# A change to a kernel

A Trainium2 kernel in Tile. Each change is traced through the code before it is run; then its result is given, and at the end why.

## The inputs

From the reference program:

~~~python
D_MODEL = 1024
BATCH = 1
SEQ = 1024
DEPTH = 1
N_META = 16
GRID_W = 64
HEAD_DIM = 128
N_Q_HEADS = 8
N_KV_HEADS = 2
Q_GROUP = N_Q_HEADS // N_KV_HEADS
Q_WIDTH = N_Q_HEADS * HEAD_DIM
KV_WIDTH = N_KV_HEADS * HEAD_DIM
RNN_WIDTH = D_MODEL
RNN_BLOCKS = 8
RNN_BLOCK = RNN_WIDTH // RNN_BLOCKS
CONV_W = 4
CONV_PAD_L = CONV_W // 2
CONV_PAD_R = CONV_W - 1 - CONV_PAD_L
RG_C = 8.0
ROPE_THETA = 10000.0
ROPE_AXIS_DIM = HEAD_DIM // 2
ROPE_PAIRS = ROPE_AXIS_DIM // 2
Q_BLOCK = 128
D_FF = ((8 * D_MODEL + 3 * 256 - 1) // (3 * 256)) * 256
IN_WIDTH = Q_WIDTH + 2 * KV_WIDTH + 2 * RNN_WIDTH + 2 * D_MODEL
EPS = 1e-6
kernel_name = 'hybrid_rglru_axial_gqa_encoder_block'
_drawn_inputs = setup_inputs
def setup_inputs(seed: int = 0) -> dict:
    key = jax.random.key(seed)
    ks = jax.random.split(key, 20)
    f32 = jnp.float32
    def nrm(k, shape, fan_in):
        return jax.random.normal(k, shape, f32) * (fan_in ** -0.5)
    x = jax.random.normal(ks[0], (BATCH, SEQ, D_MODEL), f32)
    meta_tokens = jax.random.normal(ks[1], (N_META, D_MODEL), f32)
    norm1_g = 1.0 + 0.05 * jax.random.normal(ks[2], (DEPTH, D_MODEL), f32)
    w_in = nrm(ks[3], (DEPTH, D_MODEL, IN_WIDTH), D_MODEL)
    conv_w = nrm(ks[4], (DEPTH, CONV_W, RNN_WIDTH), CONV_W)
    conv_b = 0.02 * jax.random.normal(ks[5], (DEPTH, RNN_WIDTH), f32)
    rg_wa = nrm(ks[6], (DEPTH, 2, RNN_BLOCKS, RNN_BLOCK, RNN_BLOCK), RNN_BLOCK)
    rg_ba = 0.02 * jax.random.normal(ks[7], (DEPTH, 2, RNN_WIDTH), f32)
    rg_wx = nrm(ks[8], (DEPTH, 2, RNN_BLOCKS, RNN_BLOCK, RNN_BLOCK), RNN_BLOCK)
    rg_bx = 0.02 * jax.random.normal(ks[9], (DEPTH, 2, RNN_WIDTH), f32)
    a_c = jax.random.uniform(ks[10], (DEPTH, 2, RNN_WIDTH), f32, 0.9, 0.999)
    s = a_c ** (1.0 / RG_C)
    rg_lambda = jnp.log(s) - jnp.log1p(-s)
    q_norm_g = 1.0 + 0.05 * jax.random.normal(ks[11], (DEPTH, HEAD_DIM), f32)
    k_norm_g = 1.0 + 0.05 * jax.random.normal(ks[12], (DEPTH, HEAD_DIM), f32)
    w_out = nrm(ks[13], (DEPTH, D_MODEL, D_MODEL), D_MODEL)
    norm2_g = 1.0 + 0.05 * jax.random.normal(ks[14], (DEPTH, D_MODEL), f32)
    w_ffn_in = nrm(ks[15], (DEPTH, D_MODEL, 2 * D_FF), D_MODEL)
    w_ffn_out = nrm(ks[16], (DEPTH, D_FF, D_MODEL), D_FF)
    return {'x': x, 'meta_tokens': meta_tokens, 'norm1_g': norm1_g, 'w_in': w_in,
            'conv_w': conv_w, 'conv_b': conv_b, 'rg_wa': rg_wa, 'rg_ba': rg_ba,
            'rg_wx': rg_wx, 'rg_bx': rg_bx, 'rg_lambda': rg_lambda,
            'q_norm_g': q_norm_g, 'k_norm_g': k_norm_g, 'w_out': w_out,
            'norm2_g': norm2_g, 'w_ffn_in': w_ffn_in, 'w_ffn_out': w_ffn_out}
def setup_inputs(seed=0):
    import zlib
    import numpy as np
    out = dict(_drawn_inputs(seed))
    spreads = {}
    factors = {'meta_tokens': 2.69, 'rg_ba': 41.979, 'rg_bx': 27.751, 'q_norm_g': 8.0, 'k_norm_g': 8.0}
    for name, (base, spread) in spreads.items():
        noise = np.random.default_rng([zlib.crc32(name.encode()), seed]).standard_normal(out[name].shape)
        drawn = base * np.exp(spread * noise) if base else spread * noise
        out[name] = __import__('jax').numpy.asarray(drawn.astype(out[name].dtype))
    for name, factor in factors.items():
        out[name] = (out[name] * factor).astype(out[name].dtype)
    return out
~~~

## The kernel

This version passes the check below. Parts that the changes do not touch are left out, as marked.

~~~python
import math
from itertools import chain
from contextlib import ExitStack, nullcontext
import concourse.bass as bass
import concourse.tile as tile
from concourse import mybir
from concourse._compat import with_exitstack
F32 = mybir.dt.float32
F32R = mybir.dt.float32r
F16 = mybir.dt.float16
BF16 = mybir.dt.bfloat16
AF = mybir.ActivationFunctionType
ALU = mybir.AluOpType
AX = mybir.AxisListType
ENG = mybir.EngineType
PSUM = bass.MemoryType.PSUM
D = 1024
T = 1024
NM = 16
NK = T + NM
HD = 128
NH = 8
NKV = 2
NB = 8
DFF = 2816
NF = DFF // 128
EPS = 1e-6
C0 = NM + 512
PG = 4 * C0
KC = 348
KLO = T + 128
KPAIR = KLO + T
COL_Q, COL_K, COL_XR, COL_GR, COL_GA, COL_GM = 0, 1024, 1536, 2560, 3584, 4608
N_PAGES = 15
N_T4 = 12
N_T2 = 10
N_EARLY = 4
KEEP = 5
# ... lines 39 to 63 left out
):
    nc = tc.nc
    V, S, G, PE, SP = nc.vector, nc.scalar, nc.gpsimd, nc.tensor, nc.sync
# ... lines 67 to 72 left out
    dram = ctx.enter_context(tc.tile_pool(name="dram", bufs=1, space=bass.MemoryType.DRAM))
    const = ctx.enter_context(tc.tile_pool(name="const", bufs=1))
    pages = ctx.enter_context(tc.tile_pool(name="pages", bufs=N_PAGES))
    small = ctx.enter_context(tc.tile_pool(name="small", bufs=4))
    rawp = ctx.enter_context(tc.tile_pool(name="rawp", bufs=3))
    small.tile([128, 24], F32, bufs=1, name="shift")
    def page(shape, dtype, name):
        return pages.tile(shape, dtype, tag="pg", name=name)
    def raw_tile(shape):
        return rawp.tile(shape, F32, tag="raw", name="raw")
    def f32(ap):
        return ap.bitcast(F32)
    def split(src, hi, lo, eng=None, behind=(None, None)):
        with tc.issue_after(behind[0].ins) if behind[0] else nullcontext():
            S.activation(out=hi, in_=src, func=AF.Copy)
        with tc.issue_after(behind[1].ins) if behind[1] else nullcontext():
            return (eng or V).tensor_tensor(out=lo, in0=src, in1=f32(hi), op=ALU.subtract)
    def mm3(ps, terms):
        n = len(terms)
        for k, (lh, ll, rh, rl) in enumerate(terms):
            PE.matmul(out=ps, lhsT=lh, rhs=rh, start=(k == 0), stop=False)
            PE.matmul(out=ps, lhsT=lh, rhs=rl, start=False, stop=False)
            PE.matmul(out=ps, lhsT=ll, rhs=rh, start=False, stop=(k == n - 1))
    ident = const.tile([128, 128], F32, name="ident")
    SP.dma_start(out=ident, in_=ident_in)
    ones = const.tile([1, 128], F32, name="ones")
    V.memset(ones, 1.0)
    mask = const.tile([1, 3 * KC - NK], F32, name="mask")
    V.memset(mask, -1e30)
    q_d = [dram.tile([HD, T], F32, name=f"q_d{h}") for h in range(NH)]
    rm_d = [dram.tile([128, T], F32, name=f"rm_d{b}") for b in range(NB)]
    mix_d = dram.tile([KEEP, 128, T], F32, name="mix_d")
    eps = const.tile([128, 1], F32, name="eps")
    V.memset(eps, EPS)
    def rstd_steps(sq_sum, n, count, tag, out, scale=1.0):
        k = sq_sum.shape[1]
        v, sd, r, e = (small.tile([128, 4], F32, tag=tag + nm, name=tag + nm)[:n, :k] for nm in ("v", "s", "r", "e"))
        S.activation(out=sd, in_=sq_sum, func=AF.Sqrt, scale=1.0 / count, bias=eps[:n])
        V.tensor_scalar(out=v, in0=sq_sum, scalar1=-0.5 * scale / count, scalar2=-0.5 * scale * EPS, op0=ALU.mult, op1=ALU.add)
        yield
        V.reciprocal(out=r, in_=sd)
        if k == 1:
            V.tensor_scalar(out=e, in0=r, scalar1=r, scalar2=v, op0=ALU.mult, op1=ALU.mult)
            V.tensor_scalar(out=e, in0=e, scalar1=1.5 * scale, scalar2=r, op0=ALU.add, op1=ALU.mult)
        else:
            V.tensor_tensor(out=e, in0=r, in1=r, op=ALU.mult)
            V.tensor_tensor(out=e, in0=e, in1=v, op=ALU.mult)
            V.scalar_tensor_tensor(out=e, in0=e, scalar=1.5 * scale, in1=r, op0=ALU.add, op1=ALU.mult)
        out.append(e)
        yield
    def rstd(*a):
        out = []
        for _ in rstd_steps(*a[:4], out, *a[4:]):
            pass
        return out[0]
    def norm_rows(rows, n, gain, y):
        ss = small.tile([128, 1], F32, name="ss")
        S.activation(out=y, in_=rows, func=AF.Square, accum_out=ss[:n])
        r = rstd(ss[:n], n, D, "n")
        V.scalar_tensor_tensor(out=y, in0=rows, scalar=r, in1=gain[:n], op0=ALU.mult, op1=ALU.mult)
    def real(c):
        return NM if c == 0 else 0
    kv_pool = tc.tile_pool(name="kv", bufs=1)
    kvp = kv_pool.__enter__()
    kT = kvp.tile([128, 2, NKV, NK], F32R, name="kT")
    vt = kvp.tile([128, 9, 2, NKV * HD], F16, name="vt")
    undo = kvp.tile([128, 1], F32, name="undo")
    X = [[[None, None], [None, None]], [[None, None], [None, None]]]
    for hl in range(2):
        for kh in range(2):
            X[hl][kh][0] = page([128, 4, C0], F32R, f"xn{hl}{kh}0")
            X[hl][kh][1] = page([128, 4, 512], F32R, f"xn{hl}{kh}1")
    def xs(hl, kk, c, a, b):
        return X[hl][kk // 4][c][:, kk % 4, a:b]
    psp = tc.tile_pool(name="ps0", bufs=1, space=PSUM)
    ps0 = psp.__enter__()
    def bank0(name):
        tag, bufs = ("bs", 4) if name in ("xT", "gate", "qTps") else ("bk", 4)
        return ps0.tile([128, 512], F32, tag=tag, bufs=bufs, name=name)
    bank0("gate")
    def load_block(col, eng=None, later=None):
        raw = raw_tile([128, 8, 128])
        SP.dma_start(out=raw, in_=w_in[:, col:col + 128].rearrange("(k p) c -> p k c", p=128))
        w = page([128, 2, 8, 128], F32R, "wblk")
        if later is None:
            split(raw, w[:, 0], w[:, 1], eng)
        else:
            later.append(lambda: split(raw, w[:, 0], w[:, 1], eng))
        return w
    def feat_project(ps, w, c, a, b):
        mm3(ps, [(w[:, 0, kk], w[:, 1, kk], xs(0, kk, c, a, b), xs(1, kk, c, a, b)) for kk in range(8)])
    REAL = [(0, NM, C0, 0), (1, 0, 512, 512)]
    ALL = [(0, 0, C0 // 2, 0), (0, C0 // 2, C0, C0 // 2), (1, 0, 512, C0)]
    def project(name, w, chunks):
        for c, a, e, o in chunks:
            ps = bank0(name)
            feat_project(ps[:, 0:e - a], w, c, a, e)
            yield ps[:, 0:e - a], o, e - a
    p1a_pool = tc.tile_pool(name="p1a", bufs=2)
    pa = p1a_pool.__enter__()
    g1b = pa.tile([128, D], F32, bufs=1, name="g1b")
    qgb = pa.tile([128, HD], F32, bufs=1, name="qgb")
    kgb = pa.tile([128, HD], F32, bufs=1, name="kgb")
    rope = page([128, 2, 8, HD], F32, "rope")
    cosT, sinT = rope[:, 0], rope[:, 1]
    vm = pa.tile([128, NKV * HD], F32, bufs=1, name="vm")
    xt = {}
    slots = []
    def load_x(t):
        if not slots:
            p = page([128, 2, D], F32, "xp")
            slots.extend([p[:, 0], p[:, 1]])
        d = slots.pop(0)
        if t == "m":
            xt[t] = d[:NM]
            SP.dma_start(out=xt[t], in_=meta_tokens)
        else:
            xt[t] = d
            SP.dma_start(out=d, in_=x[128 * t:128 * t + 128])
    def load_raw(col, j):
        raw = raw_tile([128, 2, 512])
        SP.dma_start(out=raw, in_=w_in[256 * j:256 * j + 256, col:col + 512].rearrange("(k p) c -> p k c", p=128))
        return raw
    def split_group(raw):
        w = page([128, 2, 2, 512], F32R, "wgrp")
        split(raw, w[:, :, 0], w[:, :, 1])
        return w
    def load_group(col):
        return [split_group(load_raw(col, j)) for j in range(4)]
    def norm1_steps(t, ys):
        ys[t] = y = pa.tile([128, D], F32, name="y")
        rows = xt.pop(t)
        ss = small.tile([128, 1], F32, name="ss")
        S.activation(out=y, in_=rows, func=AF.Square, accum_out=ss)
# ... lines 207 to 212 left out
        V.scalar_tensor_tensor(out=y, in0=rows, scalar=r[0], in1=g1b, op0=ALU.mult, op1=ALU.mult)
        yield
    def norm1_rows(t):
        y = pa.tile([128, D], F32, name="y")
        n = NM if t == "m" else 128
        norm_rows(xt.pop(t), n, g1b, y[:n])
        return t, y
    def norm1_T(t, y):
        for _ in norm1_T_steps(t, y):
            pass
    def norm1_T_steps(t, y):
        n, c, o = (NM, 0, 0) if t == "m" else (128, t // 4, real(t // 4) + 128 * (t % 4))
        src = []
        for kh in range(2):
            ps = bank0("xT")
            for k in range(4):
                PE.transpose(out=ps[:, n * k:n * k + n], in_=y[:n, 512 * kh + 128 * k:512 * kh + 128 * k + 128], identity=ident[:n, :n])
            src.append(ps[:, 0:4 * n].rearrange("p (k t) -> p k t", k=4))
        yield
        for kh in range(2):
            split(src[kh], X[0][kh][c][:, :, o:o + n], X[1][kh][c][:, :, o:o + n])
        yield
    def nat_project(ps, w, c, o, js=range(4)):
        for j in js:
            for k in range(2):
                kk = 2 * j + k
                lh, ll = xs(0, kk, c, o, o + 128), xs(1, kk, c, o, o + 128)
                PE.matmul(out=ps, lhsT=lh, rhs=w[j][:, k, 0], start=(kk == 0), stop=False)
                PE.matmul(out=ps, lhsT=lh, rhs=w[j][:, k, 1], start=False, stop=False)
                PE.matmul(out=ps, lhsT=ll, rhs=w[j][:, k, 0], start=False, stop=(kk == 7))
    def swap_terms(dst, src, sn, nh):
        s4 = src.rearrange("p h (a f i) -> p h a f i", a=2, f=2)
        d4 = dst.rearrange("p h (a f i) -> p h a f i", a=2, f=2)
        n4 = sn.rearrange("p (a f i) -> p a f i", a=2, f=2)
        for f in range(2):
            V.tensor_tensor(
                out=d4[:, :, :, f], in0=s4[:, :, :, 1 - f],
                in1=n4[:, :, f].unsqueeze(1).to_broadcast([128, nh, 2, 32]), op=ALU.mult,
            )
    def head_norm_rope(ps, n, nh, gain, t, scale):
        src = ps.rearrange("p (h d) -> p h d", h=nh)
        sq = pa.tile([128, HD], F32, name="sq")
        ss = small.tile([128, 4], F32, name="hs")
        for h in range(nh):
            S.activation(out=sq[:n], in_=src[:, h], func=AF.Square, accum_out=ss[:n, h:h + 1])
        r = rstd(ss[:n, :nh], n, HD, "h", scale)
        qn = pa.tile([128, 4, HD], F32, bufs=3, name="qn")
        for h in range(nh):
# ... lines 261 to 263 left out
        qs = pa.tile([128, 4, HD], F32, name="qs")
        swap_terms(qs[:, :nh], qn[:, :nh], sinT[:, t], nh)
        V.tensor_tensor(out=qn[:, :nh], in0=qn[:, :nh], in1=cosT[:, t].unsqueeze(1).to_broadcast([128, nh, HD]), op=ALU.mult)
        V.tensor_tensor(out=qn[:, :nh], in0=qn[:, :nh], in1=qs[:, :nh], op=ALU.add)
        return qn
    def emit_kv(t, w, ps=None):
        c, o, n = (0, 0, NM) if t == "m" else (t // 4, real(t // 4) + 128 * (t % 4), 128)
        if ps is None:
            ps = bank0("kvps")
            nat_project(ps, w, c, o)
        if t == "m":
            S.activation(out=vm[:NM], in_=ps[:NM, 256:512], func=AF.Copy)
        else:
            S.activation(out=vf[:, t], in_=ps[:, 256:512], func=AF.Copy)
        return head_norm_rope(ps[:n, 0:256], n, NKV, kgb, t, 1.0)
    def emit_kT(t, kn):
        n, o = (NM, T) if t == "m" else (128, 128 * t)
        ps = bank0("kTps")
        for h in range(NKV):
            PE.transpose(out=ps[:, n * h:n * h + n], in_=kn[:n, h], identity=ident[:n, :n])
        split(ps[:, 0:NKV * n].rearrange("p (h t) -> p h t", h=NKV), kT[:, 0, :, o:o + n], kT[:, 1, :, o:o + n])
    def emit_q(t, w):
        ps = bank0("qps")
        nat_project(ps, w, t // 4, real(t // 4) + 128 * (t % 4))
        return head_norm_rope(ps, 128, 4, qgb, t, HD ** -0.5)
    def emit_qT(t, g, qn):
        ps = bank0("qTps")
        for h in range(4):
            PE.transpose(out=ps[:, 128 * h:128 * h + 128], in_=qn[:, h], identity=ident)
        st = pa.tile([128, 4, 128], F32, name="qst")
        S.activation(out=st, in_=ps.rearrange("p (h t) -> p h t", h=4), func=AF.Copy)
        for h in range(4):
            SP.dma_start(out=q_d[4 * g + h][:, 128 * t:128 * t + 128], in_=st[:, h])
    warm = small.tile([128, 1], F32, bufs=1, name="warm")
    V.memset(warm, 1.0)
    S.activation(out=warm, in_=warm, func=AF.Sqrt)
    ys = {}
    load_x(0)
    SP.dma_start(out=g1b, in_=norm1_g.to_broadcast([128, D]))
# ... lines 303 to 306 left out
    def run(g, n=99):
        for _ in range(n):
            if next(g, g) is g:
                break
    with tc.manual_schedule(engines={ENG.PE, ENG.DVE, ENG.Activation}):
        kvs = [bank0("kvps") for _ in range(2)]
        def kv_part(t, *js):
            nat_project(kvs[t], wkv, 0, NM + 128 * t, js)
# ... lines 315 to 338 left out
    SP.dma_start(out=kgb, in_=k_norm_g.to_broadcast([128, HD]))
    SP.dma_start(out=cosT, in_=cos_in)
    SP.dma_start(out=sinT, in_=sin_in)
    SP.dma_start(out=qgb, in_=q_norm_g.to_broadcast([128, HD]))
    vf = pa.tile([128, 8, NKV * HD], F32, bufs=1, name="vf")
    ready = []
    def flush(lag):
        while len(ready) > lag:
            fn, *a = ready.pop(0)
            fn(*a)
    for t in list(range(8)) + ["m"]:
        if t != "m" and 2 <= t + 2 < 7:
            load_x(t + 3)
# ... lines 352 to 358 left out
    rows = pa.tile([88, 128], F32, bufs=1, name="rows")
    SP.dma_start(out=rows[0:16], in_=rg_ba[0].rearrange("r (b c) -> (r b) c", c=128))
    SP.dma_start(out=rows[16:32], in_=rg_bx[0].rearrange("r (b c) -> (r b) c", c=128))
    SP.dma_start(out=rows[32:48], in_=rg_lambda[0].rearrange("r (b c) -> (r b) c", c=128))
    SP.dma_start(out=rows[48:80], in_=conv_w[0].rearrange("j (b c) -> (j b) c", c=128))
    SP.dma_start(out=rows[80:88], in_=conv_b.rearrange("o (b c) -> (o b) c", c=128))
    cst = const.tile([128, 88], F32, name="cst")
    cL = const.tile([128, 16], F32, name="cL")
    ncL = const.tile([128, 16], F32, name="ncL")
    def emit_consts():
        ps = bank0("cps")
        PE.transpose(out=ps[:, 0:88], in_=rows, identity=ident[:88, :88])
        V.tensor_copy(out=cst, in_=ps[:, 0:88])
        lam = cst[:, 32:48]
        ng = const.tile([128, 16], F32, name="ng")
        z = const.tile([128, 16], F32, name="z")
        w = const.tile([128, 16], F32, name="lw")
        w2 = const.tile([128, 16], F32, name="lw2")
        acc = const.tile([128, 16], F32, name="lacc")
        V.tensor_scalar(out=ng, in0=lam, scalar1=-1.0, scalar2=None, op0=ALU.mult)
        V.tensor_tensor(out=z, in0=lam, in1=ng, op=ALU.min)
        S.activation(out=z, in_=z, func=AF.Exp)
        V.tensor_scalar(out=w, in0=z, scalar1=2.0, scalar2=None, op0=ALU.add)
        V.reciprocal(out=w, in_=w)
        V.tensor_tensor(out=w, in0=w, in1=z, op=ALU.mult)
        V.tensor_tensor(out=w2, in0=w, in1=w, op=ALU.mult)
        V.tensor_scalar(out=acc, in0=w2, scalar1=1.0 / 17, scalar2=1.0 / 15, op0=ALU.mult, op1=ALU.add)
# ... lines 386 to 388 left out
        V.tensor_tensor(out=acc, in0=acc, in1=w, op=ALU.mult)
        V.tensor_scalar(out=ng, in0=ng, scalar1=0.0, scalar2=None, op0=ALU.max)
        V.scalar_tensor_tensor(out=acc, in0=acc, scalar=2.0, in1=ng, op0=ALU.mult, op1=ALU.add)
        V.tensor_scalar(out=cL, in0=acc, scalar1=8.0, scalar2=None, op0=ALU.mult)
        V.tensor_scalar(out=ncL, in0=acc, scalar1=-8.0, scalar2=None, op0=ALU.mult)
    def emit_v():
        mx = small.tile([128, 2], F32, bufs=1, name="mx")
        V.memset(mx, 0.0)
        V.tensor_reduce(out=mx[:, 0:1], in_=vf, axis=AX.XY, op=ALU.max, apply_absolute_value=True)
        V.tensor_reduce(out=mx[:NM, 1:2], in_=vm[:NM], axis=AX.X, op=ALU.max, apply_absolute_value=True)
        m1 = small.tile([128, 1], F32, bufs=1, name="m1")
        V.tensor_tensor(out=m1, in0=mx[:, 0:1], in1=mx[:, 1:2], op=ALU.max)
        ma = small.tile([128, 1], F32, bufs=1, name="ma")
        G.partition_all_reduce(ma, m1, 128, bass.bass_isa.ReduceOp.absmax)
        V.tensor_scalar(out=ma, in0=ma, scalar1=1e-30, scalar2=None, op0=ALU.max)
        V.tensor_scalar(out=undo, in0=ma, scalar1=2.0 ** -29, scalar2=None, op0=ALU.mult)
        V.tensor_scalar(out=m1, in0=ma, scalar1=2.0 ** -14, scalar2=None, op0=ALU.mult)
        vsc = small.tile([128, 1], F32, bufs=1, name="vsc")
        V.reciprocal(out=vsc, in_=m1)
        V.memset(vt[:, 8], 0.0)
        S.activation(out=vt[:, 0:8, 0], in_=vf, func=AF.Copy, scale=vsc)
        V.scalar_tensor_tensor(out=vt[:, 0:8, 1], in0=vf, scalar=vsc, in1=vt[:, 0:8, 0], op0=ALU.mult, op1=ALU.subtract)
        for p in (0, 32):
            S.activation(out=vt[p:p + NM, 8, 0], in_=vm[:NM], func=AF.Copy, scale=vsc[:NM])
        V.scalar_tensor_tensor(out=vt[64:64 + NM, 8, 0], in0=vm[:NM], scalar=vsc[:NM], in1=vt[:NM, 8, 0], op0=ALU.mult, op1=ALU.subtract)
    for g in range(2):
# ... lines 415 to 420 left out
    emit_consts()
    cols = [c + 128 * b for b in range(NB) for c in (COL_XR, COL_GM, COL_GR)] + [COL_GA, COL_GA + 128]
    loaded = []
    def next_block():
        while cols and len(loaded) < 3:
            loaded.append(load_block(cols.pop(0)))
        return loaded.pop(0)
    xr0 = list(project("xr", next_block(), ALL))
    flush(0)
    p1a_pool.__exit__(None, None, None)
    p1b_pool = tc.tile_pool(name="p1b", bufs=1, reuse_waits="tile")
    pb = p1b_pool.__enter__()
    def load_gates(b):
        raw = pb.tile([128, 2, 2, 128], F32, name="graw")
        SP.dma_start(out=raw[:, :, 0], in_=rg_wa[0][:, b].rearrange("r c d -> c r d"))
        SP.dma_start(out=raw[:, :, 1], in_=rg_wx[0][:, b].rearrange("r c d -> c r d"))
        w = pb.tile([128, 2, 2, 2, 128], F32R, name="gw")
        split(raw, w[:, 0], w[:, 1])
        return w
    def xr_project(b, parts):
        xp = pb.tile([128, NK + 3], F32, name="xrp")
        G.memset(xp[:, 0:2], 0.0)
        G.memset(xp[:, NK + 2:NK + 3], 0.0)
        for ps, o, n in parts:
            S.activation(out=xp[:, 2 + o:2 + o + n], in_=ps, func=AF.Copy)
        xc = pb.tile([128, NK], F32, bufs=2, name="xc")
        S.activation(out=xc, in_=xp[:, 0:NK], func=AF.Identity, scale=cst[:, 48 + b:49 + b], bias=cst[:, 80 + b:81 + b])
        for j in range(1, 4):
            V.scalar_tensor_tensor(
                out=xc, in0=xp[:, j:j + NK], scalar=cst[:, 48 + 8 * j + b:49 + 8 * j + b], in1=xc, op0=ALU.mult, op1=ALU.add,
            )
        xh = pb.tile([128, 2, NK], F32R, name="xch")
        split(xc, xh[:, 0], xh[:, 1])
        return xc, xh
    def gm_project(b, w):
        sg = pb.tile([128, T], F32, name="sg")
        for ps, o, n in project("gm", w, REAL):
            S.activation(out=sg[:, o:o + n], in_=ps, func=AF.Sigmoid)
        return sg
    def gr_project(b, w, sg, tg):
        for ps, o, n in project("gr", w, REAL):
            t = tg[:, o:o + n]
            S.activation(out=t, in_=ps, func=AF.Square)
            V.tensor_scalar(out=t, in0=t, scalar1=0.044715, scalar2=1.0, op0=ALU.mult, op1=ALU.add)
            V.tensor_tensor(out=t, in0=t, in1=ps, op=ALU.mult)
            S.activation(out=t, in_=t, func=AF.Tanh, scale=math.sqrt(2.0 / math.pi))
            V.scalar_tensor_tensor(out=t, in0=t, scalar=1.0, in1=ps, op0=ALU.add, op1=ALU.mult)
            V.scalar_tensor_tensor(out=t, in0=t, scalar=0.5, in1=sg[:, o:o + n], op0=ALU.mult, op1=ALU.mult)
            yield
    def gates(b, gw, xh):
        ri = []
        for r in range(2):
            p = page([128, 2, NK], F32, "ri")
            ri.append(p)
            for kind in range(2):
                wh, wl = gw[:, 0, r, kind], gw[:, 1, r, kind]
                bias = cst[:, 16 * kind + 8 * r + b:16 * kind + 8 * r + b + 1]
                for c, a, e, o in ALL if r == 0 else REAL:
                    ps = bank0("gate")[:, 0:e - a]
                    a = o if r == 0 else NM + o
                    e = a + ps.shape[1]
                    mm3(ps, [(wh, wl, xh[:, 0, a:e], xh[:, 1, a:e])])
                    S.activation(out=p[:, kind, a:e], in_=ps, func=AF.Sigmoid, bias=bias)
        return ri
    def decays(b, ri, xc):
        aa = page([128, 2, NK], F32, "aa")
        for r in range(2):
            p = ri[r]
            lo = 0 if r == 0 else NM
            rr, ii = p[:, 0, lo:NK], p[:, 1, lo:NK]
            a1, a2 = aa[:, r, lo:NK], pb.tile([128, NK], F32, name="a2")[:, lo:NK]
            cc = slice(8 * r + b, 8 * r + b + 1)
            S.activation(out=a1, in_=rr, func=AF.Exp, scale=ncL[:, cc])
            S.activation(out=a2, in_=a1, func=AF.Square)
            S.activation(out=rr, in_=rr, func=AF.Tanh, scale=cL[:, cc])
            V.scalar_tensor_tensor(out=rr, in0=a2, scalar=1.0, in1=rr, op0=ALU.add, op1=ALU.mult)
            V.tensor_tensor(out=ii, in0=ii, in1=xc[:, lo:NK], op=ALU.mult)
        return aa
    def scans(b, ri, aa, tg):
        for r in range(2):
            rr = ri[r][:, 0, (0 if r == 0 else NM):NK]
            S.activation(out=rr, in_=rr, func=AF.Sqrt)
        for r in range(2):
            p = ri[r]
            lo = 0 if r == 0 else NM
            rr, ii, a1 = p[:, 0, lo:NK], p[:, 1, lo:NK], aa[:, r, lo:NK]
            V.tensor_tensor(out=ii, in0=ii, in1=rr, op=ALU.mult)
            if r:
                rr, ii, a1 = rr[:, ::-1], ii[:, ::-1], a1[:, ::-1]
            V.tensor_tensor_scan(out=rr, data0=a1, data1=ii, initial=0.0, op0=ALU.mult, op1=ALU.add)
        hf, hb = ri[0][:, 0, NM:NK], ri[1][:, 0, NM:NK]
        V.tensor_tensor(out=hf, in0=hf, in1=hb, op=ALU.add)
        V.tensor_tensor(out=hf, in0=hf, in1=tg, op=ALU.mult)
        SP.dma_start(out=rm_d[b], in_=hf)
    def load_head(h, later=None):
        raw = raw_tile([128, T])
        SP.dma_start(out=raw, in_=q_d[h])
        q = page([128, 2, T], F32R, "qh")
        if later is None:
            split(raw, q[:, 0], q[:, 1], G)
        else:
            later.append(lambda: split(raw, q[:, 0], q[:, 1], G))
        return q
    gw = load_gates(0)
    conv = xr_project(0, xr0)
    for b in range(NB):
        sg = gm_project(b, next_block())
        tg = pb.tile([128, T], F32, name="tg")
        gr = gr_project(b, next_block(), sg, tg)
        next(gr)
        if b + 1 == NB:
            q = load_head(0)
        ri = gates(b, gw, conv[1])
        w = next_block()
        if b + 1 < NB:
            gw = load_gates(b + 1)
        next(gr)
        aa = decays(b, ri, conv[0])
        if b + 1 < NB:
            conv = xr_project(b + 1, project("xr", w, ALL))
        scans(b, ri, aa, tg)
    def gate(dst, ps):
        S.activation(out=dst, in_=ps, func=AF.Tanh, scale=0.5)
        G.tensor_scalar(out=dst, in0=dst, scalar1=1.0, scalar2=undo, op0=ALU.add, op1=ALU.mult)
    ga0 = page([128, 2, T], F32, "gar")
    SP.dma_start(out=ga0[:, 1], in_=rm_d[0])
    w_ga = next_block()
    for ps, o, n in project("ga", w, REAL[:1]):
        gate(ga0[:, 0, o:o + n], ps)
    p1b_pool.__exit__(None, None, None)
    psp.__exit__(None, None, None)
    p2_pool = tc.tile_pool(name="p2", bufs=2, reuse_waits="tile")
    p2 = p2_pool.__enter__()
    psp = tc.tile_pool(name="ps2", bufs=1, space=PSUM, reuse_waits="tile")
    ps2 = psp.__enter__()
    def fill_bank(name):
        return ps2.tile([128, 512], F32, tag="fill", bufs=2, name=name)
    SB = [ps2.tile([128, 3, 512], F32, name=f"S{i}") for i in range(2)]
    PP = [p2.tile([128, KPAIR], F16, bufs=1, name=f"PP{i}") for i in range(4)]
    for p in PP:
        G.memset(p[:, T:KLO], 0.0)
    n_tile = [0]
    copies, maxima = [], []
    PT = {}
    def emit_scores(h, i, q):
        kv = h // 4
        n = n_tile[0]
        n_tile[0] += 1
        s = SB[n % 2]
        pair = PP[n % 4]
        if n < 2:
            PE.matmul(out=s[:, 2, NK - 2 * KC:KC], lhsT=ones, rhs=mask, start=True, stop=True)
        for j in range(3):
            a, e = KC * j, min(KC * j + KC, NK)
            qs = slice(128 * i, 128 * i + 128)
            mm3(s[:, j, 0:e - a], [(q[:, 0, qs], q[:, 1, qs], kT[:, 0, kv, a:e], kT[:, 1, kv, a:e])])
        nm = small.tile([128, 1], F32, name="nm")
        maxima.append(V.tensor_reduce(out=nm, in_=s[:, :, 0:KC], axis=AX.XY, op=ALU.max, negate=True))
        p = p2.tile([128, 3, KC], F32, name="p")
        den = small.tile([128, 1], F32, name="den")
        S.activation(out=p, in_=s[:, :, 0:KC], func=AF.Exp, bias=nm, accum_out=den)
        r = small.tile([128, 1], F32, name="pr")
        V.tensor_scalar(out=den, in0=den, scalar1=2.0 ** -14, scalar2=None, op0=ALU.mult)
        V.reciprocal(out=r, in_=den)
        pf = p.rearrange("p j k -> p (j k)")[:, 0:NK]
        S.activation(out=pair[:, 0:NK], in_=pf, func=AF.Copy, scale=r)
        copies.append(S.activation(out=pair[:, T + 64:T + 64 + NM], in_=pf[:, T:NK], func=AF.Copy, scale=r))
        for a, e, o in ((0, T, KLO), (T, NK, T + 32)):
            V.scalar_tensor_tensor(out=pair[:, o:o + e - a], in0=pf[:, a:e], scalar=r, in1=pair[:, a:e], op0=ALU.mult, op1=ALU.subtract)
        if i % 2 == 0:
            PT[h, i // 2] = p2.tile([128, 17, 256], F16, name="PT")
        SP.dma_start_transpose(
            out=PT[h, i // 2][:, :, 128 * (i % 2):128 * (i % 2) + 128], in_=pair,
        )
    def emit_pv(h, u, gar):
        kv = h // 4
        pt = PT.pop((h, u))
        ps = fill_bank("pv")[:, 0:256]
        vs = slice(HD * kv, HD * kv + HD)
        terms = [(j, 0, j) for j in range(9)] + [(j, 0, 9 + j) for j in range(8)] + [(j, 1, j) for j in range(8)]
        for n, (j, hl, m) in enumerate(terms):
            PE.matmul(out=ps, lhsT=vt[:, j, hl, vs], rhs=pt[:, m], start=(n == 0), stop=(n == len(terms) - 1))
        c = slice(256 * u, 256 * u + 256)
        V.tensor_tensor(out=gar[:, 0, c], in0=gar[:, 0, c], in1=ps, op=ALU.mult)
        G.tensor_tensor(out=gar[:, 1, c], in0=gar[:, 0, c], in1=gar[:, 1, c], op=ALU.add)
        if u % 2 == 0:
            return
        cs = slice(256 * u - 256, 256 * u + 256)
        if h < KEEP:
            SP.dma_start(out=mix_d[h][:, cs], in_=gar[:, 1, cs])
        elif h == NH - 1:
            keep(h, u // 2)
    def load_gar(h):
        g = page([128, 2, T], F32, "gar")
        SP.dma_start(out=g[:, 1], in_=rm_d[h])
        return g
    def ga_steps(w, gar, chunks=range(2)):
        for c in chunks:
            ps = fill_bank("gap")
            a = real(c)
            for k4 in range(4):
                for kk in (2 * k4, 2 * k4 + 1):
                    lh, ll, rh, rl = w[:, 0, kk], w[:, 1, kk], xs(0, kk, c, a, a + 512), xs(1, kk, c, a, a + 512)
                    PE.matmul(out=ps, lhsT=lh, rhs=rh, start=(kk == 0), stop=False)
                    PE.matmul(out=ps, lhsT=lh, rhs=rl, start=False, stop=False)
                    PE.matmul(out=ps, lhsT=ll, rhs=rh, start=False, stop=(kk == 7))
                if k4 == 3:
                    gate(gar[:, 0, 512 * c:512 * c + 512], ps)
                yield
    M, MH = {}, {}
    def behind():
        return copies[-3], maxima[-1]
    def load_mix(c, k):
        if k == 0:
            M[c] = [page([128, 4, 512], F32R, f"M{hl}{c}") for hl in range(2)]
        raw = raw_tile([128, 2, 512])
        SP.dma_start(out=raw, in_=mix_d[k:k + 2, :, 512 * c:512 * c + 512].rearrange("h d t -> d h t"))
        yield
        split(raw, M[c][0][:, k:k + 2], M[c][1][:, k:k + 2], behind=behind())
        yield
    def load_kept(h):
        MH[h] = page([128, 2, T], F32R, "MH")
        raw = raw_tile([128, T])
        SP.dma_start(out=raw, in_=mix_d[h])
        yield
        split(raw, MH[h][:, 0], MH[h][:, 1], behind=behind())
        yield
    def keep(h, c):
        if c == 0:
            MH[h] = page([128, 2, T], F32R, "MH")
        cs = slice(512 * c, 512 * c + 512)
        split(gar[h][:, 1, cs], MH[h][:, 0, cs], MH[h][:, 1, cs], behind=behind() if h < NH - 1 else (None, None))
    wo = {}
    def load_wout(j, n):
        raw = raw_tile([128, 2, 512])
        SP.dma_start(out=raw, in_=w_out[256 * j:256 * j + 256, 512 * n:512 * n + 512].rearrange("(k p) c -> p k c", p=128))
        wo[j, n] = page([128, 2, 2, 512], F32R, "wo")
        yield
        split(raw, wo[j, n][:, :, 0], wo[j, n][:, :, 1], G, behind=(copies[-3], None))
        yield
    hres = {}
    def out_half(t, n, kh, ps):
        c, o = t // 4, 128 * (t % 4)
        for j in range(2):
            w = wo[2 * kh + j, n]
            for k in range(2):
                if kh:
                    lh, ll = (MH[4 + 2 * j + k][:, hl, 512 * c + o:512 * c + o + 128] for hl in range(2))
                else:
                    lh, ll = (M[c][hl][:, 2 * j + k, o:o + 128] for hl in range(2))
                PE.matmul(out=ps, lhsT=lh, rhs=w[:, k, 0], start=(j == 0 and k == 0), stop=False)
                PE.matmul(out=ps, lhsT=lh, rhs=w[:, k, 1], start=False, stop=False)
                PE.matmul(out=ps, lhsT=ll, rhs=w[:, k, 0], start=False, stop=(j == 1 and k == 1))
            if j == 1:
                hs = hres[t][:, 512 * n:512 * n + 512]
                if kh == 0 and t < 4:
                    V.tensor_copy(out=hs, in_=ps)
                else:
                    V.tensor_tensor(out=hs, in0=hs, in1=ps, op=ALU.add)
            yield
    def out_steps():
        for j in range(2):
            p = page([128, 2, D], F32, "h")
            hres[2 * j], hres[2 * j + 1] = p[:, 0], p[:, 1]
        for n in range(2):
            for t in range(4):
                yield from out_half(t, n, 0, fill_bank("oph"))
    pend = []
    gar = {0: ga0, 1: load_gar(1)}
    steps = chain(ga_steps(w, ga0, [1]), ga_steps(w_ga, gar[1]))
    items = {
        "M0": load_mix(0, 0), "M2": load_mix(0, 2), "M4": load_kept(4), "w00": load_wout(0, 0), "w10": load_wout(1, 0),
        "w01": load_wout(0, 1), "w11": load_wout(1, 1), "w20": load_wout(2, 0), "w30": load_wout(3, 0),
        "w21": load_wout(2, 1), "w31": load_wout(3, 1),
    }
    ahead = {
        (6, 1): ["M0", (5, 0)],
        (6, 2): ["M2"],
        (6, 3): ["M0", "w00"],
        (6, 4): ["w10"],
        (6, 5): ["M2", "w00", (5, 1)],
        (6, 6): ["w01"],
        (6, 7): ["w10", "M4"],
        (7, 0): ["w11"],
        (7, 1): ["w01", (6, 0)],
        (7, 3): ["M4", "w11", "w20"],
        (7, 5): [(6, 1)],
        (7, 6): ["w30"],
        (7, 7): ["w20", "w21", "w30", "w31", "w21", "w31"],
    }
    later = {}
    for h in range(NH):
        for i in range(8):
            emit_scores(h, i, q)
            for fn in later.pop((h, i), ()):
                fn()
            if i == (1 if h < NH - 2 else 0) and h + 1 < NH:
                q_n = load_head(h + 1, later.setdefault((h, i + 2), []))
            if i == 2 and h + 2 < NH:
                w_ga = load_block(COL_GA + 128 * (h + 2), G, later.setdefault((h, 4), []))
            if i == 3 and h + 2 < NH:
                gar[h + 2] = load_gar(h + 2)
            for nm in ahead.get((h, i), ()):
                if nm in items:
                    next(items[nm])
                else:
                    keep(*nm)
            if i == 5 and h + 2 < NH:
                steps = ga_steps(w_ga, gar[h + 2])
            if (h, i) == (NH - 1, 0):
                steps = out_steps()
            if i % 2 == 1:
                if len(pend) > 1:
                    u = pend.pop(0)
                    emit_pv(*u, gar[u[0]])
                pend.append((h, i // 2))
            for _ in range(1 if h or i > 4 else 2 if i > 1 else 3):
                next(steps, None)
        q = q_n
    for _ in steps:
        pass
    for k in (0, 2):
        for _ in load_mix(1, k):
            pass
    for k in range(4):
        if k % 2 == 0 and pend:
            u = pend.pop(0)
            emit_pv(*u, gar[u[0]])
        for _ in out_half(k, 0, 1, SB[k % 2][:, k // 2]):
            pass
    p2_pool.__exit__(None, None, None)
    psp.__exit__(None, None, None)
    kv_pool.__exit__(None, None, None)
    p3_pool = tc.tile_pool(name="p3", bufs=1, reuse_waits="tile")
    p3 = p3_pool.__enter__()
    psp = tc.tile_pool(name="ps3", bufs=1, space=PSUM, reuse_waits="tile")
    ps3 = psp.__enter__()
    def bank(name):
        return ps3.tile([128, 512], F32, tag="bk", bufs=8, name=name)
    def t4(shape, dtype, name):
        return p3.tile(shape, dtype, tag="t4", bufs=N_T4, name=name)
    def t2(name):
        return p3.tile([128, 512], F32, tag="t2", bufs=N_T2, name=name)
    g2b = t4([128, D], F32, "g2b")
    SP.dma_start(out=g2b, in_=norm2_g.to_broadcast([128, D]))
    HB = {}
    def hb(name):
        if name not in HB:
            HB[name] = [page([128, 4, 512], F32R, f"{name}{hl}") for hl in range(2)]
        return HB[name]
    h_d = [dram.tile([128, D], F32, name=f"h_d{t}") for t in range(8)]
    def norm2_rows(t):
        y = t4([128, D], F32, "y2")
        norm_rows(hres[t], 128, g2b, y)
        SP.dma_start(out=h_d[t], in_=hres[t])
        return y
    def hn_T(t, y):
        ps = []
        for kh in range(2):
            p = bank("hT")
            for k in range(4):
                kk = 4 * kh + k
                PE.transpose(out=p[:, 128 * k:128 * k + 128], in_=y[:, 128 * kk:128 * kk + 128], identity=ident)
            ps.append(p.rearrange("p (k t) -> p k t", k=4))
        return ps
    def put(nm, t, src):
        o = slice(128 * (t % 4), 128 * (t % 4) + 128)
        hi, lo = hb(nm)
        return split(src, hi[:, :, o], lo[:, :, o])
    def norm2_lower(t, y):
        for nm, p in zip(("B11", "B21"), hn_T(t, y)):
            put(nm, t, p)
    def tmp(name):
        return t2(name).rearrange("p (k t) -> p k t", k=4)
    def wholes(t):
        o = slice(128 * (t % 4), 128 * (t % 4) + 128)
        r = []
        for nm in ("B11", "B21"):
            b = tmp("whole")
            hi, lo = hb(nm)
            G.tensor_tensor(out=b, in0=f32(hi)[:, :, o], in1=f32(lo)[:, :, o], op=ALU.add)
            r.append(b)
        return r
# ... lines 804 to 807 left out
        S.activation(out=c22, in_=b22, func=AF.Copy)
        V.tensor_tensor(out=c3, in0=c22, in1=b12, op=ALU.subtract)
        put("T3", t, c3)
        if bb:
            c1, c4 = bb
            V.tensor_tensor(out=c1, in0=b12, in1=c1, op=ALU.subtract)
        else:
            c1 = tmp("c1")
            (h11, l11), (h21, l21) = ([f32(p)[:, :, o] for p in hb(nm)] for nm in ("B11", "B21"))
            V.tensor_tensor(out=c1, in0=b12, in1=h11, op=ALU.subtract)
            V.tensor_tensor(out=c1, in0=c1, in1=l11, op=ALU.subtract)
        V.tensor_tensor(out=c22, in0=c22, in1=c1, op=ALU.subtract)
        urgent.append(put("T2", t, c22))
        put("B22", t, b22)
        if bb:
            V.tensor_tensor(out=c4, in0=c4, in1=c22, op=ALU.subtract)
        yield
        put("T1", t, c1)
        yield
        if not bb:
            c4 = tmp("c4")
            V.tensor_tensor(out=c4, in0=h21, in1=c22, op=ALU.subtract)
            V.tensor_tensor(out=c4, in0=c4, in1=l21, op=ALU.add)
        put("T4", t, c4)
    urgent = []
    def out_tile(t, n, kh):
        for _ in out_half(t, n, kh, bank("ops")):
            pass
    for t in range(4, 8):
        hres[t] = t4([128, D], F32, "h")
        SP.dma_start(out=hres[t], in_=x[128 * t:128 * t + 128])
    ys = {}
    xr = {}
    for t in range(4):
        xr[t] = raw_tile([128, D])
        SP.dma_start(out=xr[t], in_=x[128 * t:128 * t + 128])
        out_tile(t, 1, 1)
        V.tensor_tensor(out=hres[t], in0=hres[t], in1=xr[t], op=ALU.add)
        ys[t] = norm2_rows(t)
    for t in range(4, 8):
        out_tile(t, 0, 0)
    W = {}
    NFP = NF // 2
    act_d = [dram.tile([7, 128, 512], F32, name=f"act_d{j}") for j in range(NFP)]
    wot_d = [dram.tile([4, 128, 512], F32, name=f"wot_d{j}") for j in range(NFP)]
    def wsplit(f, nm, src, eng=None):
        w = t4([128, 2, 512], F32R, "w" + nm)
        split(src, w[:, 0], w[:, 1], eng)
        W[f, nm] = w
    def load_win(col, r=None):
        r = raw_tile([128, 8, 128]) if r is None else r.rearrange("p (k c) -> p k c", k=8)
        SP.dma_start(out=r, in_=w_ffn_in[:, col:col + 128].rearrange("(k p) c -> p k c", p=128))
        r = r.rearrange("p k c -> p (k c)")
        return r[:, 0:512], r[:, 512:1024]
    def prep_early(f, raw=None):
        for nm, a in zip(("A11", "A12"), raw or load_win(128 * f)):
            wsplit(f, nm, a)
    def prep(f):
        r = page([128, 2, D], F32, "wraw") if f % 2 else None
        a11, a12 = load_win(128 * f, r[:, 0] if f % 2 else None)
        if f == 0:
            prep_early(0, (a11, a12))
            yield
        a21, a22 = load_win(DFF + 128 * f, r[:, 1] if f % 2 else None)
        if f >= N_EARLY:
            wsplit(f, "A11", a11)
            yield
            wsplit(f, "A12", a12)
            yield
        s3 = t2("s3")
        V.tensor_tensor(out=s3, in0=a11, in1=a21, op=ALU.subtract)
        wsplit(f, "S3", s3)
        yield
        s1, s2 = t2("s1"), t2("s2")
        V.tensor_tensor(out=s1, in0=a21, in1=a22, op=ALU.add)
        V.tensor_tensor(out=s2, in0=s1, in1=a11, op=ALU.subtract)
        wsplit(f, "S2", s2)
        V.tensor_tensor(out=s2, in0=a12, in1=s2, op=ALU.subtract)
# ... lines 886 to 892 left out
    def product(f, wn, bn):
        ps = bank(wn + bn)
        w, (bh, bl) = W.pop((f, wn)), hb(bn)
        for k in range(4):
            lh, ll = (w[:, hl, 128 * k:128 * k + 128] for hl in range(2))
            PE.matmul(out=ps, lhsT=lh, rhs=bh[:, k], start=k == 0, stop=False)
            PE.matmul(out=ps, lhsT=lh, rhs=bl[:, k], start=False, stop=False)
            PE.matmul(out=ps, lhsT=ll, rhs=bh[:, k], start=False, stop=k == 3)
        return ps
    def add(o, a, b):
        V.tensor_tensor(out=o, in0=a, in1=b, op=ALU.add)
# ... lines 904 to 906 left out
    def early(f):
        ps = product(f, "A11", "B11")
        act[f] = t4([128, 2, 512], F32, "act")
        p1s[f] = act[f][:, 1]
        S.activation(out=p1s[f], in_=ps, func=AF.Copy)
        yield
        ps = product(f, "A12", "B21")
        add(act[f][:, 0], p1s[f], ps)
        S.activation(out=act[f][:, 0], in_=act[f][:, 0], func=AF.Silu)
        yield
# ... lines 917 to 919 left out
        ps = product(f, "S3", "T3")
# ... lines 921 to 924 left out
        ps = product(f, "S2", "T2")
# ... lines 926 to 928 left out
        ps = product(f, "S1", "T1")
# ... lines 930 to 933 left out
        ps = product(f, "A22", "T4")
        add(u3, u3, ps)
        V.tensor_tensor(out=act[f][:, 0], in0=act[f][:, 0], in1=u3, op=ALU.mult)
        yield
        ps = product(f, "S4", "B22")
        add(u2, u2, ps)
        S.activation(out=u2, in_=u2, func=AF.Silu)
        V.tensor_tensor(out=act[f][:, 1], in0=act[f][:, 1], in1=c22, op=ALU.mult)
        yield
    def flush_stores():
        while stores:
            d, s = stores.pop(0)
            SP.dma_start(out=d, in_=s)
    def act_sums(j):
        p, q = act.pop(2 * j), act.pop(2 * j + 1)
        s = [t2("as") for _ in range(4)]
        G.tensor_tensor(out=s[0], in0=p[:, 1], in1=q[:, 1], op=ALU.add)
        G.tensor_tensor(out=s[1], in0=s[0], in1=p[:, 0], op=ALU.subtract)
        G.tensor_tensor(out=s[2], in0=p[:, 0], in1=p[:, 1], op=ALU.subtract)
        G.tensor_tensor(out=s[3], in0=q[:, 0], in1=s[1], op=ALU.subtract)
        stores.extend((act_d[j][i], a) for i, a in enumerate((p[:, 0], q[:, 0], q[:, 1], *s)))
    def wout_sums(j):
        r = []
        for f in (2 * j, 2 * j + 1):
            w = raw_tile([128, D])
            SP.dma_start(out=w, in_=w_ffn_out[128 * f:128 * f + 128])
            r += [w[:, 0:512], w[:, 512:1024]]
        s = [t2("bs") for _ in range(4)]
        G.tensor_tensor(out=s[0], in0=r[1], in1=r[0], op=ALU.subtract)
        G.tensor_tensor(out=s[1], in0=r[3], in1=s[0], op=ALU.subtract)
        G.tensor_tensor(out=s[2], in0=r[3], in1=r[1], op=ALU.subtract)
        G.tensor_tensor(out=s[3], in0=r[2], in1=s[1], op=ALU.subtract)
        stores.extend((wot_d[j][i], a) for i, a in enumerate(s))
    preps = {}
    def step_prep(f, n=1):
        if f >= NF:
            return
        if f not in preps:
            preps[f] = prep(f)
        for _ in range(n):
            next(preps[f], None)
    ww = {}
    for t in range(4):
        out_tile(4 + t, 1, 0)
        norm2_lower(t, ys.pop(t))
        if t < 3:
            ww[4 + t] = wholes(4 + t)
    upper = {}
    def up(t):
        upper[t] = norm2_upper(t, ys.pop(t), ww.pop(t, None))
        next(upper[t])
    for t in range(4, 8):
        for n in range(2):
            out_tile(t, n, 1)
        ys[t] = norm2_rows(t)
        if t == 4:
            step_prep(0, 3)
        else:
            if t > 5:
                up(t - 2)
            if t < 7:
                prep_early(t - 4)
    def run(g):
        for _ in g:
            pass
    run(early(0))
    up(6)
    run(early(1))
    next(upper[4])
    up(7)
    run(early(2))
    prep_early(3)
    with tc.issue_after(urgent[-1].ins):
        for t in range(5, 8):
            next(upper[t])
        run(early(3))
        for t in range(4, 8):
            run(upper[t])
    step_prep(0, 5)
    wout_at = {f: j for j, f in enumerate((4, 5, 6, 8, 9, 10, 12, 14, 16, 18, 20))}
    for f in range(NF):
        for n, _ in enumerate(ffn_in(f)):
            step_prep(f + 1)
            if n == 3:
                flush_stores()
        step_prep(f + 1, 7)
        if f % 2:
            act_sums(f // 2)
        if f in wout_at:
            wout_sums(wout_at[f])
    flush_stores()
    AS = {"A11": 0, "A12": 1, "A22": 2, "S1": 3, "S2": 4, "S3": 5, "S4": 6}
    BS = {"T1": 0, "T2": 1, "T3": 2, "T4": 3}
    def load_pair(an, bn, j):
        r = t4([128, 2, 512], F32, "pr")
        SP.dma_start(out=r[:, 0], in_=act_d[j][AS[an]])
        if bn in BS:
            src = wot_d[j][BS[bn]]
        else:
            f, n = 2 * j + (bn[1] == "2"), int(bn[2] == "2")
            src = w_ffn_out[128 * f:128 * f + 128, 512 * n:512 * n + 512]
        SP.dma_start(out=r[:, 1], in_=src)
        w = page([128, 2, 2, 512], F32R, "pw")
        split(r, w[:, 0], w[:, 1])
        return w
    seq = [("A11", "B11"), ("S2", "T2"), ("A12", "B21"), ("S3", "T3"), ("S1", "T1"), ("A22", "T4"), ("S4", "B22")]
    chunks = [(i, j) for i in range(7) for j in range(NFP)]
    pairs = {}
    AHEAD = 6
    P1, U2, U3, HX = {}, {}, {}, {}
    def load_hx(q):
        hx = page([128, 4, 512], F32, "hx")
        for t in range(4):
            HX[q, t] = hx[:, t]
            SP.dma_start(out=HX[q, t], in_=h_d[4 * (q // 2) + t][:, 512 * (q % 2):512 * (q % 2) + 512])
    def store_out(q, t, src):
        r = 128 * (4 * (q // 2) + t)
        SP.dma_start(out=out[r:r + 128, 512 * (q % 2):512 * (q % 2) + 512], in_=src)
    for c in chunks[:AHEAD]:
        pairs[c] = load_pair(*seq[c[0]][:2], c[1])
    for n, (i, j) in enumerate(chunks):
# ... lines 1055 to 1058 left out
        if j == 0:
            banks = [bank("po") for _ in range(4)]
            if i == 0:
                p1 = page([128, 4, 512], F32, "p1o")
            if i == 3:
                u3 = page([128, 4, 512], F32, "u3o")
        for t in range(4):
            lh, ll = (w[:, hl, 0, 128 * t:128 * t + 128] for hl in range(2))
# ... lines 1067 to 1078 left out
        if j == NFP - 1:
            for t in range(4):
# ... lines 1081 to 1083 left out
                elif i == 1:
                    u2 = page([128, 4, 512], F32, "u2o") if t == 0 else u2
                    add(u2[:, t], p1[:, t], ps)
                elif i == 2:
# ... lines 1088 to 1101 left out
_INS = [
# ... lines 1103 to 1105 left out
_OUTS = [((1, 1024, 1024), "float32")]
# ... lines 1107 to 1120 left out
def kernel(**inputs):
# ... lines 1122 to 1128 left out
    for name, a in [(n, inputs[n]) for n in _INS] + list(_constants().items()):
        a = _np.ascontiguousarray(a)
        arrays[f"in_{name}_dram"] = a
        args.append(nc.dram_tensor(f"in_{name}_dram", a.shape, _mybir.dt.from_np(a.dtype), kind="ExternalInput").ap())
    for i, (shape, dtype) in enumerate(_OUTS):
        dt = _mybir.dt.from_np(_np.dtype(dtype))
        args.append(nc.dram_tensor(f"out_{i}_dram", shape, dt, kind="ExternalOutput").ap())
    with _tile.TileContext(nc) as tc:
        tile_hybrid_encoder_block(tc, *args)
    r = _run(nc, [arrays], core_ids=[0])
# ... lines 1139 to 1141 left out
~~~

## The check

Each version is built for the chip and then run in the instruction-level simulator with its race detector on. The run must end, and the outputs must be finite and agree with the reference within bounds. A version can fail by a data race, a semaphore race, a deadlock, NaN or inf, wrong values, a read of memory that it has not written, or a refusal by the build. The simulator fills memory that was never written with NaN and refuses most reads of bytes that still belong to an earlier tile. Tile gives a tile its slot at its first write; tiles of one tag take their slots in the order in which the code first writes them, while other ready work may be reordered; a deadlock over slots is found when the kernel is built.

## Change 1, to the kernel above

~~~diff
--- before.py
+++ after.py
@@ -482,8 +482,7 @@
                     mm3(ps, [(wh, wl, xh[:, 0, a:e], xh[:, 1, a:e])])
                     S.activation(out=p[:, kind, a:e], in_=ps, func=AF.Sigmoid, bias=bias)
         return ri
-    def decays(b, ri, xc):
-        aa = page([128, 2, NK], F32, "aa")
+    def decays(b, ri, aa, xc):
         for r in range(2):
             p = ri[r]
             lo = 0 if r == 0 else NM
@@ -495,11 +494,11 @@
             S.activation(out=rr, in_=rr, func=AF.Tanh, scale=cL[:, cc])
             V.scalar_tensor_tensor(out=rr, in0=a2, scalar=1.0, in1=rr, op0=ALU.add, op1=ALU.mult)
             V.tensor_tensor(out=ii, in0=ii, in1=xc[:, lo:NK], op=ALU.mult)
-        return aa
-    def scans(b, ri, aa, tg):
+    def roots(ri):
         for r in range(2):
             rr = ri[r][:, 0, (0 if r == 0 else NM):NK]
             S.activation(out=rr, in_=rr, func=AF.Sqrt)
+    def scans(b, ri, aa, tg):
         for r in range(2):
             p = ri[r]
             lo = 0 if r == 0 else NM
@@ -521,11 +520,14 @@
         else:
             later.append(lambda: split(raw, q[:, 0], q[:, 1], G))
         return q
+    def gate(dst, ps):
+        S.activation(out=dst, in_=ps, func=AF.Tanh, scale=0.5)
+        G.tensor_scalar(out=dst, in0=dst, scalar1=1.0, scalar2=undo, op0=ALU.add, op1=ALU.mult)
     gw = load_gates(0)
     conv = xr_project(0, xr0)
     for b in range(NB):
         sg = gm_project(b, next_block())
-        tg = pb.tile([128, T], F32, name="tg")
+        tg = pb.tile([128, T], F32, name="tg") if b + 1 < NB else raw_tile([128, T])
         gr = gr_project(b, next_block(), sg, tg)
         next(gr)
         if b + 1 == NB:
@@ -535,18 +537,19 @@
         if b + 1 < NB:
             gw = load_gates(b + 1)
         next(gr)
-        aa = decays(b, ri, conv[0])
+        aa = page([128, 2, NK], F32, "aa")
+        if b + 1 == NB:
+            ga0 = page([128, 2, T], F32, "gar")
+            SP.dma_start(out=ga0[:, 1], in_=rm_d[0])
+            for ps, o, n in project("ga", w, REAL[:1]):
+                gate(ga0[:, 0, o:o + n], ps)
+        decays(b, ri, aa, conv[0])
         if b + 1 < NB:
             conv = xr_project(b + 1, project("xr", w, ALL))
-        scans(b, ri, aa, tg)
-    def gate(dst, ps):
-        S.activation(out=dst, in_=ps, func=AF.Tanh, scale=0.5)
-        G.tensor_scalar(out=dst, in0=dst, scalar1=1.0, scalar2=undo, op0=ALU.add, op1=ALU.mult)
-    ga0 = page([128, 2, T], F32, "gar")
-    SP.dma_start(out=ga0[:, 1], in_=rm_d[0])
+        roots(ri)
+        if b + 1 < NB:
+            scans(b, ri, aa, tg)
     w_ga = next_block()
-    for ps, o, n in project("ga", w, REAL[:1]):
-        gate(ga0[:, 0, o:o + n], ps)
     p1b_pool.__exit__(None, None, None)
     psp.__exit__(None, None, None)
     p2_pool = tc.tile_pool(name="p2", bufs=2, reuse_waits="tile")
@@ -636,8 +639,7 @@
         raw = raw_tile([128, 2, 512])
         SP.dma_start(out=raw, in_=mix_d[k:k + 2, :, 512 * c:512 * c + 512].rearrange("h d t -> d h t"))
         yield
-        split(raw, M[c][0][:, k:k + 2], M[c][1][:, k:k + 2], behind=behind())
-        yield
+        yield split(raw, M[c][0][:, k:k + 2], M[c][1][:, k:k + 2], behind=behind())
     def load_kept(h):
         MH[h] = page([128, 2, T], F32R, "MH")
         raw = raw_tile([128, T])
@@ -714,6 +716,8 @@
             emit_scores(h, i, q)
             for fn in later.pop((h, i), ()):
                 fn()
+            if (h, i) == (0, 1):
+                scans(NB - 1, ri, aa, tg)
             if i == (1 if h < NH - 2 else 0) and h + 1 < NH:
                 q_n = load_head(h + 1, later.setdefault((h, i + 2), []))
             if i == 2 and h + 2 < NH:
@@ -739,9 +743,7 @@
         q = q_n
     for _ in steps:
         pass
-    for k in (0, 2):
-        for _ in load_mix(1, k):
-            pass
+    M1 = list(chain(load_mix(1, 0), load_mix(1, 2)))[-1]
     for k in range(4):
         if k % 2 == 0 and pend:
             u = pend.pop(0)
@@ -842,7 +844,8 @@
         xr[t] = raw_tile([128, D])
         SP.dma_start(out=xr[t], in_=x[128 * t:128 * t + 128])
         out_tile(t, 1, 1)
-        V.tensor_tensor(out=hres[t], in0=hres[t], in1=xr[t], op=ALU.add)
+        with tc.issue_after(M1.ins) if t == 0 else nullcontext():
+            V.tensor_tensor(out=hres[t], in0=hres[t], in1=xr[t], op=ALU.add)
         ys[t] = norm2_rows(t)
     for t in range(4, 8):
         out_tile(t, 0, 0)
~~~

### Trace

1. The hunks, in order.
 - `decays` takes `aa` as an argument, so the tile() call moves to the caller (tag "pg").
 - `scans` loses its Sqrt loop, which becomes `roots`, acting on `ri` pages.
 - `gate` moves above the b loop; it touches `ga0` and `undo`.
 - For b = 7, `tg` comes from rawp (tag "raw", 3 slots) instead of p1b.
 - For b = 7, `ga0` and its first "ga" projection move ahead of `decays`; `scans` is skipped in the loop.
 - `load_mix` yields the value of its `split`.
 - `scans(NB - 1, ri, aa, tg)` runs at (h, i) = (0, 1), inside attention.
 - `M1` is the last value of the two `load_mix(1, ·)` generators.
 - The add of `xr[0]` into `hres[0]` is traced under `tc.issue_after(M1.ins)`.

2. `roots` and `decays` for b = 0..6. The sequence stays decays, xr_project, Sqrt on rr, then scans. `aa` is still first written by the Exp in `decays`. Nothing differs in the values.

3. Pages at b = 7. X holds 8 slots. `cols` has 26 entries; the GR(7) call loads GA+128, so GR, GA and GA+128 hold 3. `q` makes 12 and the two `ri` pages 14. The second `next(gr)` ends the use of GR, leaving 13. `ga0` is written by its DMA before `aa` is written by `decays`, so `ga0` is 14th and `aa` 15th. That is exactly 15, which fits.

4. Does `load_gar(1)`, a 16th page, stall attention? It waits for GA (`w`), which `ga_steps(w, ga0, [1])` finishes in four steps at i = 0 and 1, or for `ri` and `aa`, which `scans` frees. Neither consumer needs `gar[1]` or any new page: `scans` writes into `ri`, and its DMA goes to `rm_d[7]`. The transposes on SP are other ready work that may go ahead of the waiting DMA. By i = 3, `ri` and `aa` are gone and the count is as before the change.

5. Does the late `scans` read released memory? It reads `ri` and `aa` (pages pool, still open) and `tg`, now in rawp. `a2`, `xc` and `sg` from p1b have their last uses in `decays` and `gr_project`, ahead of `p1b_pool.__exit__`. `tg` is [128, T] F32, 4096 bytes, equal to the other raw tiles. Raw slots then hold `tg`, head 0's raw and one more; `load_head(1)` follows `scans` in code, so it adds no cycle. `rm_d[7]` is read by `load_gar(7)` at (5, 3), long after its store.

6. The early "ga" projection: `w` is GA at b = 7, `project` uses `bank0` tag "bk" while ps0 is open, and `undo` comes from `emit_v`. `gate` on GpSimd sees only SBUF operands, which the Trainium skill's PSUM page requires, since GpSimd cannot access PSUM.

7. `load_mix` and `M1`. The first `next` gives the DMA and the second evaluates `split`, so `items["M0"]` and `items["M2"]` still work in two steps. `list(...)[-1]` is the return value of the last `split`, a Vector `tensor_tensor` that writes `M[1][1][:, 2:4]`. It has `.ins`, as the members of `maxima` do. No Python error.

8. The new edge: the `hres[0]` add on Vector must follow `M1`. Can `M1` always be issued without that add? `M1` needs a slot for `M[1][1]`, which the `load_mix(1, 0)` low split is first to write. Pages written before it and still needed:
 - MH[4], MH[5], MH[6], MH[7]: 4 (`load_kept(4)` and `keep`).
 - wo[j, n], j = 0..3, n = 0..1: 8, each [128, 2, 2, 512] F32R, a page of its own.
 - `h` pages for hres[0..1] and hres[2..3]: 2.
 - That is 14. `M[0]` (2) is released by `out_steps`, and `gar[7]` by the last `emit_pv` and `keep(7, 1)`; neither waits on `M[1]`.
 - `M[1][0]` is the 15th, and `M[1][1]` the 16th. `N_PAGES = 15`.
 So `M[1][1]` must wait for one of the others to be released.

9. Which can be released without `M[1][1]`?
 - wo[0..1, n]: `out_half(t, n, 0)` for t = 4..7 still reads them, with `ll` from `M[1][1]`. No.
 - wo[2..3, n] and MH: `out_tile(t, n, 1)` for t = 4..7 still reads them. Those banks have tag "bk" and come in the code after the "hT" banks of `norm2_lower(0)`, whose transposes read y2(0), computed from `hres[0]` after the add. No.
 - M[1][0]: read by the same t = 4..7 products. No.
 - The h page of hres[0..1]: released after `norm2_rows(0)` and `norm2_rows(1)`, both past the xr adds. `hres[0]` is in that page.
 Before the change this last one is the way out: `out_tile(0..3, 1, 1)` needs only MH, wo[2, 1], wo[3, 1] and hres, so the adds and norms run, the page goes free and `M[1][1]` gets it. This resolves the 16 against 15.

10. Could hres[2..3] free its page while `hres[0]` is held? `norm2_rows(2)` first writes a "t4" tile `y2`, and tiles of that tag are first written in code order, so y2(0) must come first; its Square reads `hres[0]` after the add. Also `xr[3]` is the fourth raw tile of that loop on 3 slots and needs a slot returned: the raw tiles of the two `load_mix(1, ·)` calls precede `xr[0]`, and `xr[0]` is released only by the gated add. Both routes are shut.

11. The cycle, then: `hres[0]` add → (new edge) `M1` → slot of `M[1][1]` → release of an h page → `norm2_rows(0)` → `hres[0]` add. No schedule breaks it, because each link is a data dependence, a slot order or the added NoSync edge.

12. Omitted lines: `norm2_upper`, `prep` and `ffn_in` lie after this point; `norm1_steps`, `head_norm_rope` and `emit_consts` before it, and none takes a page held here. The count rests on printed lines.

13. Weighing. The attention-side moves close: 15 pages fit, and p1b data is not read late. The `issue_after(M1.ins)` edge closes a wait loop over page slots on every schedule, and slot deadlocks are found during the build. A deadlock is forecast, with the residual risk in the page count.

Verdict before the run: it deadlocks (chance of passing: 7 in 100).

### Result

The version deadlocked.

~~~text
DeadlockException: Deadlock detected!
Tile raw_7579 (needed by I-7580, InstDMACopy from kernel.py::845) is waiting for a slot of tag 'raw' (without tag= or offset=, a tile's tag is its name) of pool 'rawp' (bufs=3); all of that tag's slots are held by raw_7403, raw_7407, raw_7548.
Tile M11_7402 (needed by I-7406, InstTensorTensor from kernel.py::89) is waiting for a slot of tag 'pg' of pool 'pages' (bufs=15); all of that tag's slots are held by M01_7401, MH_6655, MH_6927, MH_7017, MH_7335, h_6984, h_6985, wo_6752, wo_6812, wo_6902, wo_6983, wo_7113, wo_7263, wo_7297, wo_7302.
If the tiles on a line above must be live at the same time, raise bufs= for their tag or give some of them another tag.
  line 1139, in kernel: with _tile.TileContext(nc) as tc:
~~~

## Trying a fix

Steps 8 to 11 found it. `M11_7402` is `M[1][1]`; its 15 holders are `M01_7401`, four `MH`, two `h`, eight `wo`. `raw_7579` is `xr[1]`, behind two `load_mix` raws and `xr[0]`. `t == 0` is at fault; the edge must follow the first `h` page's release.

~~~diff
--- before.py
+++ after.py
@@ -845,5 +845,5 @@
         SP.dma_start(out=xr[t], in_=x[128 * t:128 * t + 128])
         out_tile(t, 1, 1)
-        with tc.issue_after(M1.ins) if t == 0 else nullcontext():
+        with tc.issue_after(M1.ins) if t == 2 else nullcontext():
             V.tensor_tensor(out=hres[t], in0=hres[t], in1=xr[t], op=ALU.add)
         ys[t] = norm2_rows(t)
~~~

The ungated adds of `hres[0]` and `hres[1]` return their raw slots, and `norm2_rows(0)` and `norm2_rows(1)` end the first `h` page. `M[1][1]` takes it, `M1` runs, and then `hres[2]` may be added. `xr[2]` can reuse `xr[1]`'s slot, and the counts stay at 15 pages and 3 raws. The remaining risk is a fault in the late `scans` that the deadlock hid; the traced counts make that less likely. Chance of passing: 87 in 100.

The patched version passed the check.

The pass bears out the cause: with the edge at `t == 2` the loop over slots is gone, and nothing that the deadlock hid fails the check; the patched version was not run on a chip. The patch cures the fault. It gives up holding the add of `hres[0]` behind `M1`; the edge now holds the add of `hres[2]` instead. By the code, `t == 3` or dropping the edge would also break the loop, but no run tried either. That `raw_7579` is `xr[1]` is likely, since the message gives line 845 and not `t`.

## Why change 1 failed

A NoSync edge orders like a dependence, so it may not put the only release that can free a slot behind the instruction that waits for that slot. The text of the check gives the rule for slots: a tile takes its slot at its first write, and a deadlock over slots is found during the build. The starting kernel has the same 16 claims on 15 slots. It was protected because no edge held its `xr` adds, so the norms could free a page. The edge carried no data.

On a chip. The build stops while the instructions are being ordered, so no program exists and nothing reaches a chip.

The trace in hindsight. The forecast was right, by the real cause. Steps 8 to 11 decided it, and the holders in the message match their count.

Step 10 is right that `xr[3]` needs a raw slot returned; the message shows that the shortage likely begins already at `xr[1]`, because both mix raws are still held. Its conclusion stands.

The message lists no attention tile among the blocked, so it shows no sign of the doubt in step 4 about `load_gar(1)`. The patched version keeps the moved `scans` and the early "ga" projection, and it passed with them, which agrees with steps 3 to 6. Step 12 rested on left-out lines, and the holder list agrees with it.

To carry over. When an added ordering edge holds one instruction behind another, list which slots the other still waits for and check whether they can be freed only by the held instruction or by work that depends on it; here 16 claims on 15 slots relied on such a release.
